# A change to a kernel

A Trainium2 kernel in raw Bass. Each change is traced through the code before it is run; then its result is given, and at the end why.

## The inputs

From the reference program:

~~~python
D_MODEL = 1024
BATCH = 1
SEQ = 256
DEPTH = 2
NORM_EPS = 1e-6
D_FF = 256 * ((8 * D_MODEL // 3 + 255) // 256)
CHUNK = 64
MIX_W = D_MODEL
M_DH = 64
M_W = MIX_W // 4
M_HEADS = M_W // M_DH
R_DH = 64
R_W = MIX_W // 4
R_HEADS = R_W // R_DH
ROPE_BASE = 10000.0
G_DH = 128
G_W = MIX_W - M_W - R_W
G_HEADS = G_W // G_DH
CONV_K = 4
IN_SIZES = (M_W, M_W, M_W, M_W, M_HEADS, M_HEADS,
            R_W, R_W, R_W, R_W,
            G_W, G_W, G_W, G_W, G_HEADS, G_HEADS)
IN_W = sum(IN_SIZES)
D_MIX = D_MODEL
GLA_HEADS = 4
GLA_WIDTH = D_MIX // 2
GLA_DV = GLA_WIDTH // GLA_HEADS
GLA_DK = GLA_DV // 2
GLA_GATE_RANK = 16
GLA_GATE_NORMALIZER = 16.0
SGU_WIDTH = D_MIX - GLA_WIDTH
SGU_GROUPS = 4
SGU_GROUP_DIM = SGU_WIDTH // SGU_GROUPS
SGU_WINDOW = 128
COL_Q = GLA_HEADS * GLA_DK
COL_K = GLA_HEADS * GLA_DK
COL_V = GLA_WIDTH
COL_R = GLA_WIDTH
COL_A = GLA_GATE_RANK
COL_SU = SGU_WIDTH
COL_SV = SGU_WIDTH
PEER_HEADS = 8
PEER_NKEYS = 128
PEER_TOPK = 16
PEER_DQ = 256
def setup_inputs(seed=0):
    out = dict(first_inputs(seed))
    for name, value in second_inputs(seed + 1).items():
        if name != "x":
            out[name + "_2"] = value
    return out
def setup_inputs(seed=0):
    import zlib
    import numpy as np
    out = dict(_drawn_inputs(seed))
    spreads = {}
    factors = {'m_i_bias': 64.0,
     'm_out_norm': 4.452,
     'r_out_norm': 4.469,
     'g_out_norm': 3.413,
     'ffn2_norm': 3.595,
     'b_gate_2': 4.482,
     'gla_norm_g_2': 7.229,
     'sgu_ln_g_2': 7.656,
     'sgu_ln_b_2': 18.335,
     'sgu_b_2': 17.37}
    for name, (base, spread) in spreads.items():
        noise = np.random.default_rng([zlib.crc32(name.encode()), seed]).standard_normal(out[name].shape)
        drawn = base * np.exp(spread * noise) if base else spread * noise
        out[name] = __import__('jax').numpy.asarray(drawn.astype(out[name].dtype))
    for name, factor in factors.items():
        out[name] = (out[name] * factor).astype(out[name].dtype)
    return out
~~~

## The kernel

This version passes the check below. Parts that the changes do not touch are left out, as marked.

~~~python
from contextlib import ExitStack
import numpy as np
import concourse.bass as bass
from concourse import mybir
F32 = mybir.dt.float32
U32 = mybir.dt.uint32
F32R = mybir.dt.float32r
F16 = mybir.dt.float16
ALU = mybir.AluOpType
ACT = mybir.ActivationFunctionType
AX_X = mybir.AxisListType.X
P = 128
D = 1024
T = 256
NB = T // P
DC = D // P
DEPTH = 2
# ... lines 18 to 40 left out
C_ID, C_TRI, C_ONE, C_IOTA = 0, 128, 256, 384
# ... lines 42 to 45 left out
P_ALOG = P_BIAS + 12
P_W16 = P_ALOG + 4
P_N = P_W16 + 128
# ... lines 49 to 51 left out
FFN_STAGES = [("xT", 8, 0), ("ffn", 2 * FT, 3 * FT)]
MIX1_STAGES = [("xT", 8, 0), ("small", 1, 0), ("gT", 1, 0), ("ttk", 4, 4), ("cums", 1, 0), ("ttv", 4, 4), ("rows", 1, 0), ("ksum", 1, 0),
# ... lines 54 to 63 left out
MIX2_STAGES = [("xT", 8, 0), ("small", 1, 0), ("logg", 1, 0), ("tt", 4, 4), ("tok", 0, 16), ("diag", 2, 0)]
MIX2_STAGES += [(f"lvl{n}", 2, 0) for n in range(LEVELS + 1)]
MIX2_STAGES += [("gla", 2, 0), ("yT0", 4, 0), ("sgu", 2, 0), ("yT1", 4, 0), ("wout", 0, 8)]
PEER_STAGES = [("xT", 8, 0), ("tt", 16, 16), ("score", 4, 0), ("U", U_FIRST, U_FIRST), ("selT", 1, 0),
# ... lines 68 to 70 left out
def plan():
    base, k, j, u = {}, 0, 0, 0
    parts = []
    for l in range(DEPTH):
        parts += [(f"ffn1{l}", FFN_STAGES), (f"mix1{l}", MIX1_STAGES), (f"ffn2{l}", FFN_STAGES)]
    for l in range(DEPTH):
        parts += [(f"mix2{l}", MIX2_STAGES), (f"peer{l}", PEER_STAGES)]
    for part, stages in parts:
# ... lines 79 to 85 left out
def build_program(nc, x, stream, consts, consts1, levels, p1, p2, swt, wa, wgu, rows1, rows2, rows3, out):
    ctx = ExitStack()
    with ctx:
        def sem(name):
            return ctx.enter_context(nc.semaphore(name))
        def at(name, place, shape, dt=F32):
            t = nc.alloc_sbuf_tensor_at(name, shape, dt, offset=SBUF_BASE + place)
            return t[tuple(slice(0, n) for n in shape)]
# ... lines 94 to 101 left out
        xcs = at("xsp", place, [P, DC, 2, T], F32R)
        xsp = xcs.rearrange("p c s t -> p s c t")
# ... lines 104 to 128 left out
        st = at("st", place, [P, 32])
        moments = st[:, 24:28].rearrange("p (b s) -> p b s", b=NB)
# ... lines 131 to 133 left out
        w16 = at("w16", place + 224, [P, 2, 128], F32R)
# ... lines 135 to 139 left out
        ident = cst[:, C_ID:C_ID + 128]
# ... lines 141 to 150 left out
                return a
            names = "abcd"[:len(shape)]
            return a.rearrange(f"p ({' '.join(names)}) -> p {' '.join(names)}",
                               **{m: s for m, s in zip(names, shape)})
        xs = area(NB, D)
        y = area(NB, D)
# ... lines 157 to 162 stand in the diff
        usum = xs[:, 0, 2 * T:3 * T]
        mark = used[0]
        cst1 = area(C_N1)
        pr1 = area(DEPTH, P_N)
        mqk = area(4, T)
        cin = area(12, T + 4)
# ... lines 169 to 219 left out
        TI = over(xs[:, 0:1, :], "p (a t) -> p a t", a=8, t=P)
        WI = over(xs[:, 1:2, :], "p (a t) -> p a t", a=8, t=P)
# ... lines 222 to 228 left out
        wa_sb = area(DC, 16)
# ... lines 230 to 254 left out
        job_done = sem("job_done")
# ... lines 256 to 258 left out
        first_in = sem("first_in")
        const_in = sem("const_in")
# ... lines 261 to 292 left out
        def ev(name):
            if name not in named:
                named[name] = sem(name)
            return named[name]
# ... lines 297 to 300 left out
        class Group:
            def __init__(self, part, name):
                self.k, self.j, self.u = BASE[part, name]
            def bank(self, q):
                return W[(self.k + q) % 4]
            def claim(self, pe, q, it=0):
                n = (self.k + q) // 4
                if n > 0:
                    pe.wait_ge(bank_free[(self.k + q) % 4], n + it)
            def ready(self, eng, q):
                eng.wait_ge(job_done, self.j + q + 1)
            def ready_unit(self, eng, i, it=0):
                eng.wait_ge(unit_done, self.u + i + 1 + it)
            def free(self, ins, q):
                ins.then_inc(bank_free[(self.k + q) % 4], 1)
            def freed(self, eng, q, it=0):
                eng.wait_ge(bank_free[(self.k + q) % 4], (self.k + q) // 4 + 1 + it)
            def unit(self, pe, i, it=0):
                n = self.u + i
                pe.wait_ge(low_done, n + 1 + it)
                return wsp[:, n % SPLIT, :, :]
        class Pairs(Group):
            def bank(self, c):
                return W[(self.k + c // 2) % 4][:, T * (c % 2):T * (c % 2) + T]
            def both(self, c):
                return W[(self.k + c // 2) % 4][:, :]
            def free(self, ins, c, n=1):
                ins.then_inc(bank_free[(self.k + c // 2) % 4], n)
            def freed(self, eng, c):
                eng.wait_ge(bank_free[(self.k + c // 2) % 4], (self.k + c // 2) // 4 + 1 + c % 2)
# ... lines 331 to 353 left out
            def upto(self, n):
                while self.next <= min(n, UNITS - 1):
                    self.one(self.next)
                    self.next += 1
# ... lines 358 to 372 left out
        def _(sp):
# ... lines 374 to 376 left out
            sp.dma_start(pr1[:, :, :], p1.rearrange("l p n -> p l n")).then_inc(first_in, 16)
# ... lines 378 to 451 left out
        def serve(pool, a, times=1):
            for _ in range(times):
                served[0] += 1
                pool.wait_ge(ev("square_ready"), served[0])
                pool.tensor_tensor(a, a, mhalf.broadcast_to(a.shape), ALU.pow).then_inc(ev("rsqrt_ready"), 1)
        def pool_mix1(pool, step, part, l):
            serve(pool, st[:, 2:3])
            serve(pool, st[:, 3:4])
# ... lines 460 to 470 left out
            pool.tensor_tensor(ro[:, :, :, 0, :], r4[0], r4[1], ALU.subtract)
# ... lines 472 to 480 left out
            for _ in range(2):
# ... lines 482 to 484 left out
        def _(pool):
# ... lines 486 to 492 left out
            for l in range(DEPTH):
                serve(pool, st[:, 2:3])
                serve(pool, st[:, 3:4])
                if l == 0:
                    pool.dma_start(masks, levels[LEVELS:2 * LEVELS].rearrange("n p t -> p n t")).then_inc(const_in, 16)
                    pool.dma_start(cst1, consts1).then_inc(const_in, 16)
                    pool.dma_start(pr2[:, :, :], p2.rearrange("l p n -> p l n")).then_inc(const_in, 16)
                    pool.wait_ge(const_in, 48)
                    load_rows(rows2[0, 0], rows2[0, 1])
                pool_mix1(pool, step, f"mix1{l}", l)
                serve(pool, st[:, 2:3])
                serve(pool, st[:, 3:4])
            h_added(pool, f"mix1{DEPTH - 1}")
            pool.dma_start(final_row, rows1.partition_broadcast(P)).then_inc(side_in, 16)
            serve(pool, st[:, 2:3])
            serve(pool, st[:, 3:4])
            serve(pool, moments[:, 0, 1:2])
            serve(pool, moments[:, 1, 1:2])
            for l in range(DEPTH):
# ... lines 512 to 519 left out
                for m in range(LEVELS + 1):
# ... lines 521 to 525 left out
                    pool.tensor_tensor(d4[:, :, 0:s], mid, b4[:, :, 0:s], ALU.subtract)
                    pool.tensor_tensor(d4[:, :, s:2 * s], b4[:, :, s:2 * s], mid, ALU.subtract)\
# ... lines 528 to 541 left out
                with pool.Fori(0, POOL_LOWS // RING) as it:
                    for n in range(first, first + RING):
                        pool.wait_ge(high_done, n + 1 + RING * it)
                        dst = wsp[:, n % SPLIT, :, :]
                        pool.tensor_tensor(dst[:, 1, :], ring[:, n % RING, :], dst[:, 0, :].bitcast(F32), ALU.subtract)                            .then_inc(low_done, 1)
# ... lines 547 to 565 left out
        def _(pe):
            PARTS = ((0, 0), (0, 1), (1, 0))
            def busy_bank(G, q, n):
                G.claim(pe, q)
                for _ in range(n):
                    pe.matmul(G.bank(q)[:, :], lhsT=xsp[:, 0, 6, 0:128],
                              rhs=xcs[:, 4, :, :].rearrange("p s t -> p (s t)"), start=True, stop=True)
            def product_unit(G, i, out_, it=0, x=None):
                w = G.unit(pe, i, it)
                for c in range(DC):
                    if x is not None:
                        x.freed(pe, c)
                    for n, (a, b) in enumerate(PARTS):
                        mm = pe.matmul(out_, lhsT=w[:, a, 128 * c:128 * c + 128], rhs=xsp[:, b, c, :],
                                       start=(c == 0 and n == 0), stop=(c == DC - 1 and n == 2))
                mm.then_inc(unit_done, 1)
            def wide_unit(G, i, out_, it=0, x=None):
                w = G.unit(pe, i, it)
                for c in range(DC):
                    if x is not None:
                        x.freed(pe, c)
                    pe.matmul(out_, lhsT=w[:, 0, 128 * c:128 * c + 128], rhs=xcs[:, c, :, :].rearrange("p s t -> p (s t)"),
                              start=(c == 0), stop=False)
# ... lines 589 to 594 stand in the diff
                    G.claim(pe, q)
                for _ in range(busy):
                    pe.matmul(G.both(6), lhsT=xsp[:, 0, 6, 0:128], rhs=xcs[:, 4, :, :].rearrange("p s t -> p (s t)"),
                              start=True, stop=True)
# ... lines 599 to 606 stand in the diff
                    for _ in range(6):
                        pe.matmul(ACC[0][:, :], lhsT=xsp[:, 0, 6, 0:128],
                                  rhs=xcs[:, 4, :, :].rearrange("p s t -> p (s t)"), start=True, stop=True)
# ... lines 610 to 617 stand in the diff
            def make_xT(part, src, name, count, first=0, n=DC, busy=0):
                G = Group(part, name)
                busy_bank(G, 3, busy)
                for q in range(n):
                    c = first + q
                    G.claim(pe, q)
                    if q == 0:
                        pe.wait_ge(ev(count[0]), count[1])
                    for b in range(NB):
                        mm = pe.transpose(G.bank(q)[:, 128 * b:128 * b + 128], src[:, b, 128 * c:128 * c + 128], ident)
                    mm.then_inc(job_done, 1)
                return G
            def down_unit(G, i, act, first, last, it=0):
                w = G.unit(pe, i, it)
                for b in range(NB):
# ... lines 633 to 635 left out
                        mm = pe.matmul(ACC[2 * b + n][:, :], lhsT=act[:, pa, 128 * b:128 * b + 128],
                                       rhs=w[:, pw, 512 * n:512 * n + 512],
                                       start=(first and m == 0), stop=(last and m == 2))
                        if last and m == 2 and n == 0:
                            mm.then_inc(ev("half_block"), 1)
                    if last and b == 0:
# ... lines 642 to 648 stand in the diff
                    for m in range(2):
                        G.claim(pe, 2 * t + m, it)
                        wide_unit(G, i + m, G.bank(2 * t + m)[:, :], 6 * it, X if t == 0 and m == 0 else None)
                def down(t, first, last, it=0):
                    pe.wait_ge(act_low, tiles + t + 1 + 2 * it)
                    down_unit(G, min(3 * t + 4, 3 * FT - 1), hsp[:, t % 2, :, :], first, last, 6 * it)
# ... lines 655 to 659 left out
                down(1, False, False)
                with pe.Fori(0, (FT - 4) // 2) as it:
                    for t in (3, 4):
                        gate_up(t, it)
                        down(t - 1, False, False, it)
                gate_up(FT - 1)
# ... lines 666 to 672 stand in the diff
                    for q in range(first, n):
                        G.claim(pe, q)
                        product_unit(G, q, G.bank(q)[:, 0:T])
                K = Group(part, "tok")
                def tokens(t):
                    g, i = t // 4, t % 4
                    if t == 0:
                        acc_claim(pe, part)
                    elif i == 0 and g >= 2:
                        pe.wait_ge(tok_taken, 8 * l + 2 * (g - 1))
                    w = K.unit(pe, t)
                    for cc in range(2):
                        c = 2 * i + cc
                        for b in range(NB):
                            for n, (px, pw) in enumerate(PARTS):
                                mm = pe.matmul(ACC[2 * (g % 2) + b][:, :], lhsT=xsp[:, px, c, 128 * b:128 * b + 128],
                                               rhs=w[:, pw, 512 * cc:512 * cc + 512],
                                               start=(c == 0 and n == 0), stop=(c == DC - 1 and n == 2))
                    mm.then_inc(unit_done, 1)
                G = Group(part, "small")
                G.claim(pe, 0)
                pe.wait_ge(ev("w16_low"), l + 1)
                for c in range(DC):
                    X.freed(pe, c)
                    for m, (px, pw) in enumerate(PARTS):
                        mm = pe.matmul(G.bank(0)[0:16, 0:T], lhsT=w16[:, pw, 16 * c:16 * c + 16], rhs=xsp[:, px, c, :],
                                       start=(c == 0 and m == 0), stop=(c == DC - 1 and m == 2))
                mm.then_inc(job_done, 1)
                R, G = G, Group(part, "gT")
                channels("ttk", 1)
                R.freed(pe, 0)
                G.claim(pe, 0)
                for b in range(NB):
                    mm = pe.transpose(G.bank(0)[:, 16 * b:16 * b + 16], rows8[0:16, 128 * b:128 * b + 128],
                                      ident[0:16, 0:16])
                mm.then_inc(job_done, 1)
                channels("ttk", 4, 1)
                G = Group(part, "cums")
                G.claim(pe, 0)
# ... lines 712 to 717 left out
                pe.matmul(o[:, 20:24], lhsT=ones, rhs=cg[:, 1, 4:8], start=True, stop=True).then_inc(job_done, 1)
                channels("ttv", 4)
                G = Group(part, "rows")
                G.claim(pe, 0)
                pe.wait_ge(ev("pk_ready"), l + 1)
                for b in range(NB):
                    mm = pe.transpose(G.bank(0)[0:8, 128 * b:128 * b + 128], pk[:, b, :], ident)
                mm.then_inc(job_done, 1)
                def head_sums(name, sq_):
                    G = Group(part, name)
                    G.claim(pe, 0)
# ... lines 729 to 732 left out
                    mm.then_inc(job_done, 1)
# ... lines 734 to 736 left out
                def spread(name, src, first, n):
                    G = Group(part, name)
                    for q in range(2):
                        G.claim(pe, q)
                        for i in range(2):
                            r = first + 2 * q + i
                            mm = pe.matmul(G.bank(q)[:, T * i:T * i + T],
                                           lhsT=ident[0:n, r:r + 1].to_broadcast([n, P]), rhs=src[0:n, :],
                                           start=True, stop=True)
                        mm.then_inc(job_done, 1)
# ... lines 747 to 750 left out
                G.claim(pe, 0)
                pe.wait_ge(ev("mrow_ready"), l + 1)
                for b in range(NB):
                    mm = pe.transpose(G.bank(0)[:, 4 * b:4 * b + 4], mrow[0:4, 128 * b:128 * b + 128], ident[0:4, 0:4])
                mm.then_inc(job_done, 1)
                G = Group(part, "brow")
                G.claim(pe, 0)
                pe.wait_ge(ev("brk_ready"), l + 1)
                for b in range(NB):
                    mm = pe.transpose(G.bank(0)[0:4, 128 * b:128 * b + 128], brk[:, b, :], ident)
                mm.then_inc(job_done, 1)
                def pair_products(name, first):
                    G = Group(part, name)
                    for q in range(2):
                        G.claim(pe, q)
                        for i in range(2):
                            for b in range(NB):
                                t = slice(128 * b, 128 * b + 128)
# ... lines 769 to 771 left out
                        mm.then_inc(job_done, 1)
# ... lines 773 to 780 left out
                for half in range(2):
                    bb.freed(pe, half)
                    inv0.claim(pe, half)
                    for m in range(4):
                        mm = pe.transpose(inv0.bank(half)[:, 128 * m:128 * m + 128], n8[:, 4 * half + m, :], ident)
                    mm.then_inc(job_done, 1)
# ... lines 787 to 789 left out
                def turn(n):
                    made = inv0 if n == 0 else Group(part, f"add{n}")
                    G = Group(part, f"turn{n}")
                    for half in range(2):
                        made.freed(pe, half)
                        G.claim(pe, half)
                        for m in range(4):
                            mm = pe.transpose(G.bank(half)[:, 128 * m:128 * m + 128], TI[:, 4 * half + m, :], ident)
                        mm.then_inc(job_done, 1)
                def mul(n):
                    made = inv0 if n == 1 else Group(part, f"add{n - 1}")
                    G = Group(part, f"mul{n}")
                    for half in range(2):
                        made.freed(pe, half)
                        G.claim(pe, half)
# ... lines 805 to 808 left out
                        mm.then_inc(job_done, 1)
                def add(n):
                    masked, turned, G = Group(part, f"mul{n}"), Group(part, f"turn{n - 1}"), Group(part, f"add{n}")
                    lhs, rhs = (WI, XI) if n < LEVELS - 1 else (XI, WI)
                    for half in range(2):
                        masked.freed(pe, half)
                        turned.freed(pe, half)
                        G.claim(pe, half)
# ... lines 817 to 820 left out
                        mm.then_inc(job_done, 1)
                def keys_values(n):
                    G = Group(part, f"gtr{n}")
                    for q in range(2):
                        i = 2 * n + q
                        G.claim(pe, q)
                        for b in range(NB):
                            t = slice(128 * b, 128 * b + 128)
                            pe.transpose(G.bank(q)[:, 128 * b:128 * b + 128], cT[:, 4 + i, t], ident)
                            mm = pe.transpose(G.bank(q)[:, 256 + 128 * b:384 + 128 * b], cT[:, 8 + i, t], ident)
                        mm.then_inc(job_done, 1)
                def head_scores(name, qk, q0, k0, pair):
# ... lines 833 to 835 left out
                    for b in range(NB):
                        for i in (2 * pair, 2 * pair + 1):
# ... lines 838 to 841 left out
                            else:
                                pe.matmul(G.bank(i)[:, 256:384], lhsT=kh[:, 128:256], rhs=qh[:, 128:256],
                                          start=True, stop=True).then_inc(job_done, 1)
                def head_out(name, p, v, n, of):
                    G, scores = Group(part, name), Group(part, of)
                    for b in range(NB):
# ... lines 848 to 855 left out
                        mm.then_inc(job_done, 1)
# ... lines 857 to 891 left out
                for q in range(4):
# ... lines 893 to 897 left out
                    mm.then_inc(job_done, 1)
# ... lines 899 to 911 left out
                def heads(name, pairs):
# ... lines 913 to 918 left out
                    mm.then_inc(job_done, 1)
# ... lines 920 to 952 left out
            def mix2(part, l):
                X = norm_xT(part, h, ("ln_first", 2 * l + 1), ("ln_ready", 2 * l + 1), 20 if l else 41, part)
# ... lines 955 to 962 left out
                mm.then_inc(job_done, 1)
                S, G, QK4 = G, Group(part, "logg"), Group(part, "tt")
                for q in range(4):
                    QK4.claim(pe, q)
                    product_unit(QK4, q, QK4.bank(q)[:, 0:T])
                    if q == 0:
# ... lines 969 to 974 left out
                        mm.then_inc(job_done, 1)
# ... lines 976 to 992 left out
                def diagonal():
# ... lines 994 to 998 left out
                    for m in range(2):
                        for b in range(NB):
                            for odd in range(2):
# ... lines 1002 to 1005 left out
                                if m and b:
                                    mm.then_inc(job_done, 1)
                def level_products(n):
# ... lines 1009 to 1012 left out
                    for m in range(2):
                        for b in range(NB if n < LEVELS else 1):
                            for odd in range(2):
# ... lines 1016 to 1023 left out
                                if m and (b or n == LEVELS):
                                    mm.then_inc(job_done, 1)
# ... lines 1026 to 1037 left out
                for b in range(NB):
# ... lines 1039 to 1045 left out
                    mm.then_inc(job_done, 1)
# ... lines 1047 to 1052 left out
                for b in range(NB):
# ... lines 1054 to 1057 left out
                    mm.then_inc(job_done, 1)
# ... lines 1059 to 1064 left out
                for c in range(4, 8):
                    Y1.freed(pe, c - 4)
                    down_unit(G, c, xsp[:, :, c, :], False, c == 7)
            def peer(part, l):
                X = norm_xT(part, h, ("ln_first", 2 * l + 2), ("ln_ready", 2 * l + 2), 20, part + "s")
                G = Group(part, "tt")
                for q in range(16):
                    G.claim(pe, q)
                    product_unit(G, q, G.bank(q)[:, 0:T], x=None if q else X)
# ... lines 1074 to 1076 left out
                for b in range(NB):
                    for i in range(PH):
# ... lines 1079 to 1081 left out
                        if b and i % 2 == 0:
                            G.claim(pe, i // 2)
# ... lines 1084 to 1087 left out
                        if b and i % 2:
                            mm.then_inc(job_done, 1)
                G = Group(part, "U")
                with pe.Fori(0, U_FIRST // UNITS_BODY) as it:
                    for q in range(UNITS_BODY):
                        G.claim(pe, q, it * (UNITS_BODY // 4))
                        product_unit(G, q, G.bank(q)[:, 0:T], it * UNITS_BODY)
                for q in range(U_FIRST // UNITS_BODY * UNITS_BODY, U_FIRST):
                    G.claim(pe, q)
                    product_unit(G, q, G.bank(q)[:, 0:T])
                G = Group(part, "selT")
                G.claim(pe, 0)
                pe.wait_ge(ev("sel_ready"), 3 * (l + 1))
                for s in range(3):
                    mm = pe.transpose(G.bank(0)[:, 128 * s:128 * s + 128], selv[:, 1, s, :], ident)
                mm.then_inc(job_done, 1)
                acc_claim(pe, part)
                U2 = Group(part, "U2")
                for q in range(U_FIRST, NKEYS):
                    U2.claim(pe, q - U_FIRST)
# ... lines 1108 to 1133 left out
            for l in range(DEPTH):
                ffn(f"ffn1{l}", 3 * l + 1, 2 * l * FT)
                mix1(f"mix1{l}", l)
                ffn(f"ffn2{l}", 3 * l + 3, (2 * l + 1) * FT)
# ... lines 1138 to 1141 left out
        def _(act):
            step = Chain(act, act_step)
            split = Splitter(act, True)
            def xsp_highs(part, name, gain, first=0, n=DC, dst=xsp):
# ... lines 1146 to 1151 left out
            def x_highs(part, gain):
                G = Pairs(part, "xT")
                for c in range(0, DC, 2):
                    G.ready(act, c + 1)
                    if gain is not None:
                        for d in (c, c + 1):
                            act.activation(xsp[:, 0, d, :], G.bank(d), ACT.Copy, scale=gain[:, d:d + 1]).then_inc(xsp_high, 1)
                    else:
                        act.activation(xsp[:, 0, c:c + 2, :], G.both(c).rearrange("p (c t) -> p c t", c=2), ACT.Copy)\
                           .then_inc(xsp_high, 2)
            def head_squares(G, q, d, waste, sums):
                for b in range(NB):
                    G.ready(act, q + b)
                    for i in range(4):
                        c = slice(d * i, d * i + d)
# ... lines 1167 to 1169 left out
            def squares(before=None):
                for b in range(NB):
                    for n in range(2):
                        if before is None:
                            act.wait_ge(x_in[b], 16)
                        elif n == 0:
                            act.wait_ge(ev("h_half"), NB * acc_use[before] + b + 1)
                        elif b == 0:
                            act.wait_ge(ev("h_first"), acc_use[before] + 1)
                        else:
                            h_added(act, before)
                        s = slice(512 * n, 512 * n + 512)
                        act.activation(xs[:, b, s], h[:, b, s], ACT.Square, scale=1.0 / 32,
                                       accum_out=st[:, 8 + 2 * b + n:9 + 2 * b + n]).then_inc(ev("sumsq_half"), 1)
            normed = [0]
            def ln_squares():
                for b in range(NB):
                    act.wait_ge(ev("mean_ready"), NB * normed[0] + b + 1)
                    act.activation(xs[:, b, :], h[:, b, :], ACT.Square, bias=moments[:, b, 0:1], accum_out=st[:, b:b + 1])\
                       .then_inc(ev("sumsq"), 1)
                normed[0] += 1
            def ffn(part, l, gain, before, tiles):
                squares(before)
                split.upto(Group(part, "ffn").u)
# ... lines 1194 to 1196 left out
                x_highs(part, pr1[:, l, gain:gain + 8])
                G = Group(part, "ffn")
# ... lines 1199 to 1218 left out
                        split.one(G.u + 3 * t + 2, it)
                        high(t, it)
                split.next = G.u + 3 * (FT - 1)
                split.upto(G.u + 3 * FT - 2)
                gate(FT - 1)
                split.upto(G.u + 3 * FT - 1)
# ... lines 1225 to 1233 stand in the diff
                    split.upto(G.u + q + 2)
                    G.ready_unit(act, q)
                    src = G.bank(q)[:, 0:T]
                    act.activation(cin[:, tile, 3:3 + T], src, ACT.Copy)
                    G.free(act.activation(cT[:, tile, :], src, ACT.Copy,
                                          scale=pr1[:, l, P_CONV + 4 * tile + 3:P_CONV + 4 * tile + 4]), q)
# ... lines 1240 to 1246 left out
                for q in range(4):
                    channel("ttk", q, 4 + q)
                    if q == 0:
# ... lines 1250 to 1252 left out
                        act.activation(nea, pr1[:, l, P_ALOG:P_ALOG + 4], ACT.Exp)
# ... lines 1254 to 1301 left out
                def taken(g):
                    K.ready_unit(act, 4 * g + 3)
                    for b in range(NB):
# ... lines 1305 to 1307 left out
                        elif g == 1:
                            act.activation(vaug[:, b, :, 0:64], o[:, 0:256].rearrange("p (h d) -> p h d", h=4), ACT.Copy)
                            ins = act.activation(tok[:, b, 0:256], o[:, 256:512], ACT.Sigmoid)
                        elif g == 2:
# ... lines 1312 to 1376 left out
                def out_squares(b):
                    G = Group(part, f"out{b}")
                    G.ready(act, 0)
                    for i in range(4):
                        c = slice(128 * i, 128 * i + 128)
# ... lines 1382 to 1385 left out
                xsp_highs(part, "yT0", pr1[:, l, P_Y:P_Y + 8], 0, 4)
# ... lines 1387 to 1391 left out
                xsp_highs(part, "yT1", pr1[:, l, P_Y:P_Y + 8], 4, 4)
                split.upto(Group(part, "wout1").u + 5)
            def mix2(part, l):
                act.wait_ge(ev("wa_in"), 16 * (l + 1))
                act.activation(w16[:, 0, :], wa_sb.rearrange("p c n -> p (c n)"), ACT.Copy).then_inc(ev("wa_high"), 1)
# ... lines 1397 to 1440 left out
                split.upto(Group(part, "wout").u + DC + 1)
# ... lines 1442 to 1515 left out
            for l in range(DEPTH):
                ffn(f"ffn1{l}", l, P_FFN1, f"ffn2{l - 1}" if l else None, 2 * l * FT)
                mix1(f"mix1{l}", l)
                ffn(f"ffn2{l}", l, P_FFN2, f"mix1{l}", (2 * l + 1) * FT)
            squares(f"ffn2{DEPTH - 1}")
# ... lines 1521 to 1525 left out
        def _(dve):
            step = Chain(dve, dve_step)
            ts, tt, stt = dve.tensor_scalar, dve.tensor_tensor, dve.scalar_tensor_tensor
            split = Splitter(dve, False)
            lows = [0]
            def xsp_lows(part, name, gain, first=0, n=DC, dst=xsp):
                G = Group(part, name)
                for q in range(n):
# ... lines 1534 to 1536 left out
                    G.free(stt(dst[:, 1, c, :], G.bank(q)[:, 0:T], 1.0 if gain is None else gain[:, c:c + 1],
                               dst[:, 0, c, :].bitcast(F32), ALU.mult, ALU.subtract), q)
            def x_lows(part, gain):
                G = Pairs(part, "xT")
                for c in range(0, DC, 2):
                    lows[0] += 2
                    dve.wait_ge(xsp_high, lows[0])
                    if gain is not None:
                        for d in (c, c + 1):
                            G.free(stt(xsp[:, 1, d, :], G.bank(d), gain[:, d:d + 1], xsp[:, 0, d, :].bitcast(F32),
                                       ALU.mult, ALU.subtract), d)
                    else:
                        G.free(tt(xsp[:, 1, c:c + 2, :], G.both(c).rearrange("p (c t) -> p c t", c=2),
                                  xsp[:, 0, c:c + 2, :].bitcast(F32), ALU.subtract), c, 2)
# ... lines 1551 to 1557 left out
            def rms_scale():
                for b in range(NB):
                    root[0] += 1
                    dve.wait_ge(ev("sumsq_half"), 2 * root[0])
                    ts(st[:, 2 + b:3 + b], st[:, 8 + 2 * b:9 + 2 * b], st[:, 9 + 2 * b:10 + 2 * b], EPS1, ALU.add, ALU.add)\
                        .then_inc(ev("square_ready"), 1)
            def scaled():
                asked[0] += 1
# ... lines 1566 to 1585 stand in the diff
                G, i = last
                if b == 0:
                    blocks[0] += 1
                for n in range(2):
                    if n == 0:
                        dve.wait_ge(ev("half_block"), NB * (blocks[0] - 1) + b + 1)
                    elif b == 0:
# ... lines 1593 to 1596 left out
                    if sums:
                        ins = stt(hs, hs, scale_h, ACC[2 * b + n][:, :], ALU.mult, ALU.add,
                                  accum_out=st[:, 4 + 2 * b + n:5 + 2 * b + n])
# ... lines 1600 to 1608 left out
            def ffn(part, l, gain, tiles):
                rms(part, pr1[:, l, gain:gain + 8])
                G = Group(part, "ffn")
# ... lines 1612 to 1626 left out
                def low(t, it=0):
                    dve.wait_ge(prod_done, tiles + t + 1 + 2 * it)
                    dve.wait_ge(act_high, tiles + t + 1 + 2 * it)
                    tt(hsp[:, t % 2, 1, :], prod[:, t % 2, :], hsp[:, t % 2, 0, :].bitcast(F32), ALU.subtract)\
# ... lines 1631 to 1643 left out
                        up(t, it)
                        low(t, it)
                split.next = G.u + 3 * (FT - 1)
                split.upto(G.u + 3 * FT - 2)
                gate_sum(FT - 1)
                split.upto(G.u + 3 * FT - 1)
# ... lines 1650 to 1655 stand in the diff
                for b in range(NB):
                    summed[0] += 1
                    dve.wait_ge(ev("head_sums"), summed[0])
                    ts(ss[:, b, :], ss[:, b, :], 1.0 / d, eps, ALU.mult, ALU.add).then_inc(ev("square_ready"), 1)
                for b in range(NB):
                    w, o, g, y_ = (a.rearrange("p (h d) -> p h d", h=4)
# ... lines 1662 to 1668 left out
            def mix1(part, l):
                rms(part, pr1[:, l, P_MIX:P_MIX + 8])
                dve.memset(cin[:, :, 0:3], 0.0)
                step(dve.memset(vaug[:, :, :, 64:65], 1.0))
                split.upto(Group(part, "ttk").u + 2)
# ... lines 1674 to 1676 left out
                tt(g16[:, :, 0:12], o[:, :, 0:12],
                   pr1[:, l, P_BIAS:P_BIAS + 12].unsqueeze(1).broadcast_to([P, NB, 12]), ALU.add)
# ... lines 1679 to 1681 left out
                split.upto(Group(part, "ttk").u + 3)
                dve.wait_ge(ev("gate_ln"), l + 1)
                stt(cg[:, :, 0:4], g16[:, :, 4:8], 0.0, lsg[:, 2, :, 0:4], ALU.min, ALU.subtract)
# ... lines 1685 to 1687 left out
                def conv(name, q, tile):
                    G = Group(part, name)
                    split.upto(G.u + q + (3 if name in ("ttk", "ttv") else 2))
                    G.freed(dve, q)
                    for tap in range(3):
                        w = pr1[:, l, P_CONV + 4 * tile + tap:P_CONV + 4 * tile + tap + 1]
# ... lines 1694 to 1697 left out
                conv("ttk", 0, 4)
                dve.wait_ge(ev("beta_exp"), l + 1)
                step(ts(bet, bet, 1.0, None, ALU.add))
                dve.reciprocal(bet, bet).then_inc(ev("beta_ready"), 1)
                for q in range(1, 4):
                    conv("ttk", q, 4 + q)
# ... lines 1704 to 1708 left out
                tt(el, gl, cs[:, :, 4:8], ALU.subtract).then_inc(ev("gcols_ready"), 1)
                tt(pk[:, :, 0:4], g16[:, :, 0:4], cs[:, :, 0:4], ALU.subtract)
# ... lines 1711 to 1720 left out
                def rsqrt_sums(name, dst, scale):
# ... lines 1722 to 1725 left out
                    ts(dst, dst, scale, scale * EPS1, ALU.mult, ALU.add).then_inc(ev("square_ready"), 1)
# ... lines 1727 to 1734 left out
                for q in range(2):
                    G.ready(dve, q)
                    dve.wait_ge(ev("egb_ready"), 4 * l + 2 * q + 2)
                    for i in range(2):
                        for b in range(NB):
                            a = 2 * q + i
                            ins = ts(dec[:, a, b, :], G.bank(q)[:, T * i + 128 * b:T * i + 128 * b + 128],
                                     pk[:, b, 4 + a:5 + a], 0.0, ALU.subtract, ALU.min)
# ... lines 1743 to 1779 left out
                def halves(name):
                    G = Group(part, name)
                    for half in range(2):
                        G.ready(dve, half)
                        yield G, half, G.bank(half)[:, :].rearrange("p (a t) -> p a t", a=4), slice(4 * half, 4 * half + 4)
# ... lines 1785 to 1787 left out
                def subtract(n):
                    buf = TI if n < LEVELS - 1 else WI
                    for G, half, o, a in halves(f"add{n}"):
                        if n == LEVELS - 1:
                            Group(part, "turn5").freed(dve, half)
                        G.free(tt(buf[:, a, :], buf[:, a, :], o, ALU.subtract), half)
                split.upto(K.u + 2)
                for G, half, o, a in halves("inv0"):
                    step(tt(XI[:, a, :], o, lvl(0).unsqueeze(1).broadcast_to([P, 4, P]), ALU.mult))
                    G.free(tt(TI[:, a, :], ident.unsqueeze(1).broadcast_to([P, 4, P]), XI[:, a, :], ALU.subtract), half)
# ... lines 1798 to 1801 left out
                subtract(1)
                G = Group(part, "bM")
                for q in range(2):
                    G.ready(dve, q)
                    for i in range(2):
                        a = 2 * q + i
                        ts(ew[:, a, 0:256], G.bank(q)[:, T * i:T * i + T], pk[:, 0, a:a + 1], 0.0,
                           ALU.subtract, ALU.max)
                        ins = ts(ew[:, a, 256:384], G.bank(q)[:, T * i + 128:T * i + T], pk[:, 1, a:a + 1], 0.0,
                                 ALU.subtract, ALU.max)
# ... lines 1812 to 1859 left out
                ts(ssm, ssm, 1.0 / 64, EPS1, ALU.mult, ALU.add).then_inc(ev("square_ready"), 1)
# ... lines 1861 to 1878 left out
                for b in range(NB):
                    summed[0] += 1
                    dve.wait_ge(ev("head_sums"), summed[0])
                    ts(ssq[:, b, :], ssq[:, b, :], 1.0 / 128, EPS1, ALU.mult, ALU.add).then_inc(ev("square_ready"), 1)
# ... lines 1883 to 1898 left out
            def layer_norm(n, part=None, last=None):
# ... lines 1900 to 1916 left out
                if part is None:
                    dve.memset(st[:, 31:32], 0.0).then_inc(side_free, 1)
# ... lines 1919 to 1941 left out
                dve.memset(st[:, 31:32], 0.0).then_inc(rows_free, 1)
                dve.memset(st[:, 30:31], 0.0).then_inc(ev("ln_ready"), 1)
            def mix2(part, l):
# ... lines 1945 to 2005 left out
                dve.tensor_copy(st[:, 29:30], ident[:, 0:1]).then_inc(ev("at_ready"), 1)
# ... lines 2007 to 2023 left out
                ts(bag[:, :, 1:2], bag[:, :, 1:2], EPS2, None, ALU.add).then_inc(ev("square_ready"), 1)
# ... lines 2025 to 2033 left out
                dve.memset(st[:, 31:32], 0.0).then_inc(rows_free, 1)
# ... lines 2035 to 2050 left out
                dve.memset(st[:, 30:31], 0.0).then_inc(ev("y_ready"), 1)
# ... lines 2052 to 2063 left out
            def peer(part, l):
# ... lines 2065 to 2144 left out
                dve.memset(st[:, 31:32], 0.0).then_inc(acc_free, 1)
# ... lines 2146 to 2220 left out
                def low(j, it=0):
                    dve.wait_ge(act_high, it * 12 + (TILES + NKEYS * l + j + 1))
                    tt(hsp[:, j % 2, 1, :], arena[:, bass.ds(it * (12 * T) + j * T, T)],
                       hsp[:, j % 2, 0, :].bitcast(F32), ALU.subtract).then_inc(act_low, 1)
# ... lines 2225 to 2248 left out
                dve.memset(st[:, 31:32], 0.0).then_inc(side_free, 1)
# ... lines 2250 to 2296 left out
def lay_out(v):
    units = np.empty((UNITS, P, 1024), np.float32)
    first = {n: u for n, (_, _, u) in BASE.items()}
    def put(part, name, a, i=0, step=1):
        u = first[part, name] + i
        units[u:u + step * (len(a) - 1) + 1:step] = a
    def ffn(part, gate, up, down):
# ... lines 2304 to 2374 left out
~~~

## The check

Each version is built for the chip and then run in the instruction-level simulator with its race detector on. The run must end, and the outputs must be finite and agree with the reference within bounds. A version can fail by a data race, a semaphore race, a deadlock, NaN or inf, wrong values, a read of memory that it has not written, or a refusal by the build. The simulator fills memory that was never written with NaN and refuses most reads of bytes that still belong to an earlier tile.

## Change 1, to the kernel above

~~~diff
--- before.py
+++ after.py
@@ -157,6 +157,7 @@
         sil = area(2, T)
         prod = area(2, T)
         masks = area(LEVELS, P)
+        diag = y[:, :, 0:P]
         def lvl(n):
             return masks[:, n, :]
         gsum = xs[:, 0, 0:2 * T].rearrange("p (a t) -> p a t", a=2)
@@ -589,6 +590,21 @@
                     mm = pe.matmul(out_[:, 0:T], lhsT=w[:, 1, 128 * c:128 * c + 128], rhs=xsp[:, 0, c, :],
                                    start=False, stop=(c == DC - 1))
                 mm.then_inc(unit_done, 1)
+            def scaled_xT(part, n, busy):
+                G = Pairs(part, "xT")
+                for q in range(4):
+                    G.claim(pe, q)
+                for _ in range(busy):
+                    pe.matmul(G.both(6), lhsT=xsp[:, 0, 6, 0:128], rhs=xcs[:, 4, :, :].rearrange("p s t -> p (s t)"),
+                              start=True, stop=True)
+                for b in range(NB):
+                    pe.wait_ge(ev("diag_ready"), 2 * n + b + 1)
+                    for c in range(DC):
+                        mm = pe.matmul(G.bank(c)[:, 128 * b:128 * b + 128], lhsT=h[:, b, 128 * c:128 * c + 128],
+                                       rhs=diag[:, b, :], start=True, stop=True)
+                        if b == 1:
+                            mm.then_inc(job_done, 1)
+                return G
             def norm_xT(part, src, first, second, busy, between=None):
                 G = Pairs(part, "xT")
                 for q in range(4):
@@ -599,8 +615,6 @@
                 for c in range(DC):
                     if c == 0:
                         pe.wait_ge(ev(first[0]), first[1])
-                    elif c == DC // 2 and first[0] == "xs_ready":
-                        pe.wait_ge(ev(first[0]), first[1] + 1)
                     pe.transpose(G.bank(c)[:, 0:128], src[:, 0, 128 * c:128 * c + 128], ident)
                 if between is not None:
                     acc_claim(pe, between)
@@ -610,8 +624,6 @@
                 for c in range(DC):
                     if c == 0:
                         pe.wait_ge(ev(second[0]), second[1])
-                    elif c == DC // 2 and second[0] == "xs_ready":
-                        pe.wait_ge(ev(second[0]), second[1] + 1)
                     pe.transpose(G.bank(c)[:, 128:256], src[:, 1, 128 * c:128 * c + 128], ident)\
                       .then_inc(job_done, 1)
                 return G
@@ -642,7 +654,7 @@
                         mm.then_inc(ev("first_block"), 1)
                 mm.then_inc(unit_done, 1)
             def ffn(part, n, tiles):
-                X = norm_xT(part, xs, ("xs_ready", 4 * n - 3), ("xs_ready", 4 * n - 1), 9 if n > 1 else 0)
+                X = scaled_xT(part, n - 1, 9 if n > 1 else 0)
                 G = Group(part, "ffn")
                 def gate_up(t, it=0):
                     i = 3 * t - 1 if t else 0
@@ -666,7 +678,7 @@
                 down(FT - 2, False, False)
                 down(FT - 1, False, True)
             def mix1(part, l):
-                X = norm_xT(part, xs, ("xs_ready", 12 * l + 5), ("xs_ready", 12 * l + 7), 9)
+                X = scaled_xT(part, 3 * l + 1, 9)
                 pe.wait_ge(const_in, 48)
                 def channels(name, n, first=0):
                     G = Group(part, name)
@@ -1225,9 +1237,9 @@
                 high(FT - 1)
                 split.upto(G.u + 3 * FT + 1)
             def mix1(part, l):
-                squares(f"ffn1{l}")
                 act.wait_ge(const_in, 48)
                 act.activation(w16[:, 0, :], pr1[:, l, P_W16:P_W16 + 128], ACT.Copy).then_inc(ev("w16_high"), 1)
+                squares(f"ffn1{l}")
                 x_highs(part, pr1[:, l, P_MIX:P_MIX + 8])
                 def channel(name, q, tile):
                     G = Group(part, name)
@@ -1566,20 +1578,12 @@
                 dve.wait_ge(ev("rsqrt_ready"), asked[0])
             def rms(part, gain):
                 rms_scale()
-                for b in range(NB):
-                    scaled()
-                    for n in range(2):
-                        s = slice(512 * n, 512 * n + 512)
-                        ts(xs[:, b, s], h[:, b, s], st[:, 2 + b:3 + b], None, ALU.mult).then_inc(ev("xs_ready"), 1)
-                if part[0:3] == "mix":
-                    l = int(part[-1])
-                    dve.wait_ge(const_in, 48)
-                    dve.wait_ge(ev("w16_high"), l + 1)
-                    tt(w16[:, 1, :], pr1[:, l, P_W16:P_W16 + 128], w16[:, 0, :].bitcast(F32), ALU.subtract)\
-                        .then_inc(ev("w16_low"), 1)
-                split.upto(Group(part, "ttk" if part[0:3] == "mix" else "ffn").u + 1)
                 if part == "ffn10":
                     dve.wait_ge(first_in, 32)
+                for b in range(NB):
+                    scaled()
+                    ts(diag[:, b, :], ident, st[:, 2 + b:3 + b], None, ALU.mult).then_inc(ev("diag_ready"), 1)
+                split.upto(Group(part, "ttk" if part[0:3] == "mix" else "ffn").u + 1)
                 x_lows(part, gain)
             blocks = [0]
             def add_block(b, last, scale_acc, scale_h, sums=False):
@@ -1650,6 +1654,11 @@
                 up(FT - 1)
                 low(FT - 1)
                 split.upto(G.u + 3 * FT)
+                if part[0:4] == "ffn1":
+                    dve.wait_ge(const_in, 48)
+                    dve.wait_ge(ev("w16_high"), l + 1)
+                    tt(w16[:, 1, :], pr1[:, l, P_W16:P_W16 + 128], w16[:, 0, :].bitcast(F32), ALU.subtract)\
+                        .then_inc(ev("w16_low"), 1)
                 add_to_h(part, (G, 3 * FT - 1), 0.5, 1.0)
             summed = [0]
             def head_norms(G, q, d, eps, dst, gate, buf, ss):
~~~

### Trace

1. Hunks in order.
   - `diag = y[:, :, 0:P]`: a new name over the first 128 columns of each block of `y`, fp32 [128, 2, 128].
   - `scaled_xT`: PE claims four `W` banks, waits on `diag_ready`, multiplies `h` by `diag`, increments `job_done`.
   - `norm_xT`: two `xs_ready` branches are removed.
   - PE `ffn` and `mix1` call `scaled_xT` with index `n - 1` and `3 * l + 1`.
   - ACT `mix1`: the `w16_high` activation moves ahead of `squares`.
   - DVE `rms`: the `xs` scaling goes, `diag` writes arrive, `first_in` moves earlier, the `w16` low part leaves.
   - DVE `ffn`: for `ffn1`, the `w16` low part now stands before `add_to_h`.

2. Is the product the scaled transpose? PE computes `lhsT.T @ rhs`. With `lhsT=h[:, b, 128c:128c+128]` and `rhs=diag[:, b, :]`, output row m, column n is the sum over k of h[k, 128c+m]·diag[k, n]. DVE writes `ts(diag[:, b, :], ident, st[:, 2 + b:3 + b], None, ALU.mult)`, so diag[k, n] is zero off the diagonal and holds token k's factor on it. The output is h[n, 128c+m]·scale[n], which the transposes of scaled `xs` gave. Off-diagonal zeros meet finite `h`. Operands are fp32 SBUF [128, 128] and the output is fp32 PSUM; the `cums` product with `lhsT=ones, rhs=cg[...]` has the same form.

3. Does `start=True` destroy neighbours in a shared bank? `Pairs.bank(c)` puts c=0 and c=1 in the two 256-column halves of one bank, and b picks 128 columns inside. Trip b=0, c=0 writes columns 0–127; c=1 writes 256–383; b=1, c=0 writes 128–255; the last, c=7, writes 384–511 of the fourth bank. The Trainium skill's PSUM page says that `first_mm` clears written bits over the bank and quadrants, not data. No product accumulates onto an earlier one, so all four pieces survive.

4. Do the job counts match? Only b=1 increments, eight times for c=0..7, the figure `("xT", 8, 0)` declares. ACT waits `G.ready(act, c + 1)`: for c=0 two jobs, for c=6 all eight. When job c+1 arrives, both blocks of both halves of that pair are written, since b=0 came earlier and PE matmuls complete in program order. PE then moves to other banks. The busy products write `G.both(6)` before the real ones overwrite it on the same queue.

5. Are the `diag_ready` thresholds right? Each `rms` increments twice. Order is ffn10, mix10, ffn20, ffn11, mix11, ffn21. PE gets 3l from `ffn1` (3l+1−1), 3l+1 from `mix1`, 3l+2 from `ffn2` (3l+3−1): 0,1,2,3,4,5. The waits are 1 and 2 on the first call, 7 and 8 for ffn11, 11 and 12 on the last. All increments come from DVE in program order.

6. Who writes `h`, `ident` and the factor before they are read?
   - First call: ACT waits `x_in[b]`, squares `h`, increments `sumsq_half`; DVE waits `2 * root[0]`, increments `square_ready`; Pool computes the power and increments `rsqrt_ready`; DVE waits in `scaled()`, writes `diag`, increments. PE's read of block b is therefore behind that block's DMA.
   - Later calls read `h` that DVE itself wrote and ACT waited for through `h_half`, `h_first` or `h_added`.
   - `ident` is in `cst`, now read by DVE; the wait for `first_in, 32` stands before the loop, not after it. The load lines are left out except `pr1`'s 16, so a second 16 covering `cst` fits but is not shown.

7. Can `h` be overwritten while PE reads it? The next DVE write waits on `half_block`, attached to matmuls issued after these on PE. In-order completion closes it. `x_lows` also waits on `xsp_high`, whose last increments ACT posts after all eight jobs.

8. Does the new use of `y` collide? `diag` is dead once the eight jobs complete. DVE leaves `x_lows` only after that, and ACT and Pool work on mixer data follows PE jobs later than `xT`. In the other direction, `y` from `mix1` is consumed by the transposes for `yT0` and `yT1` before the output product is complete, and DVE adds that product to `h` before the next `rms`. Old `diag` reads precede the next write likewise. Overlays of `y` in the unseen allocations would obey the same phase boundaries; an overlay written early is not shown.

9. Does dropping the `xs` writes remove an order that something needed? `xs` remains ACT's scratch for squares, and `gsum`, `usum`, `TI` and `WI` lie over it. Their writers come after DVE's waits for all `sumsq_half`, or after products depending on them. The next `squares` waits for `h` of the finished part. No other printed line waits on `xs_ready`.

10. Can the moved `w16` work form a cycle? DVE at the end of `ffn1` waits `w16_high` at l+1, then does `add_to_h`; ACT's `squares` in `mix1` waits for that `add_to_h`. Had the activation stayed behind `squares`, each would wait on the other. The diff puts it first: ACT ends `ffn` with `split.upto(G.u + 3 * FT + 1)`, waits `const_in, 48`, writes `w16[:, 0, :]`, then squares. That last split may need a slot released by PE. DVE has already done `low(FT - 1)` and `split.upto(G.u + 3 * FT)`, so PE can finish units through 3FT−1 without `add_to_h`. Slot reuse needs unit 3FT+1−`SPLIT`, at most 3FT−1 for two or more slots. No cycle forms.

11. Does `const_in` arrive? Pool issues the three loads after two `serve` calls for ffn10, both fed by `rms_scale`. DVE reaches its new wait much later. Full count 48 covers all three.

12. Is `w16` reused safely for l=1? PE read it in `small` of mix10, and `mix11`'s parts are written after the whole of that mixer and one more part, near the end of ffn11. DVE reads the high half behind `w16_high`, writes the low half and increments `w16_low`; PE waits l+1.

13. Weighing: the riskiest items are the swap of waits between ACT and DVE, closed by placing the activation before `squares`, and `diag` inside `y`, closed by the eight-job wait and the phase order. Left-out overlays or a reuse of the name `diag_ready` are residual risks only. The forecast is that the version passes.

Verdict before the run: it passes the check (chance of passing: 84 in 100).

### Result

The version passed the check.

## Why change 1 passed

A near version failed with a data race:

~~~text
RaceCondition: Single-core race (core 0)
READ(cst_64) without proper synchronization with prior op WRITE(cst_64) that updates first_in to 16, but this READ only waited on first_in >= 0. The prior op is SDMA packets on HWDGE queue of SP (qSPDynamicHW) engines 0,1,2,3,4,5,6,7,8,9,10,11,12,13,14,15 (#2 on engine 0).
Prior Instruction I-87 :  SP DMACopy out=[dt.float32@cst_64_set:[[512, 128], [1, 512]]] in=[dt.float32@in_consts_set:[[512, 128], [1, 512]]] queue=qSPDynamicHW mode=Copy oob_is_err=True cce_op=AluOpType.bypass single_packet=False ant_dge_precooked=True  update:S[first_in]+=16
[cut]
~~~

From that version to this one:

~~~diff
--- before.py
+++ after.py
@@ -1579,10 +1579,10 @@
             def rms(part, gain):
                 rms_scale()
+                if part == "ffn10":
+                    dve.wait_ge(first_in, 32)
                 for b in range(NB):
                     scaled()
                     ts(diag[:, b, :], ident, st[:, 2 + b:3 + b], None, ALU.mult).then_inc(ev("diag_ready"), 1)
                 split.upto(Group(part, "ttk" if part[0:3] == "mix" else "ffn").u + 1)
-                if part == "ffn10":
-                    dve.wait_ge(first_in, 32)
                 x_lows(part, gain)
             blocks = [0]
~~~

The riskiest new access is DVE's read of `ident` in `ts(diag[:, b, :], ident, st[:, 2 + b:3 + b], None, ALU.mult)`. `ident` is the first 128 columns of `cst`, which a DMA fills. Before the change, the scaling loop in `rms` read only `h` and `st`. The wait `dve.wait_ge(first_in, 32)` could therefore stand after that loop, ahead of `x_lows`, which reads the gain.

The near version kept that position. Its message names I-87, the SP DMA that writes `cst_64` and raises `first_in` to 16, and a read that "only waited on first_in >= 0". The reader's id is cut, but the only printed read of `cst` between the two positions of the wait is the `diag` write in `ffn10`. The waits in `scaled()` lead back to `x_in` through ACT and Pool, not to the constants.

Moving the wait above the loop orders the read behind both 16s: I-87's and that of `pr1`. The rule comes from the message: a read must be synchronized with the DMA that wrote its bytes, here by a wait on that DMA's semaphore. The Trainium skill's DMA page agrees that landing is known only at the full increment. Later parts need no new wait, because DVE has already passed this one.

The other place is `w16`: its activation now stands before `squares` on ACT, so DVE's wait on `w16_high` does not depend on the `add_to_h` that follows it.

On a chip. No chip run of this version is shown, and a pass in the simulator leaves that open.

The trace in hindsight. The forecast was right. Step 6 decided it: it noted that DVE now reads `ident` and that the wait on `first_in` "stands before the loop, not after it".



Step 6 left open whether the second 16 of `first_in` comes from the `cst` load, whose line is left out; I-87 settles that. Step 8 rested partly on left-out mixer lines for other users of `y`. Step 10 rested on the left-out part of the `Splitter` body, of which only `upto` is printed. The pass shows that neither faulted in the simulator.

To carry over. When a change makes an engine read a DMA-loaded constant earlier than before, check that its wait on that load's semaphore, at the full count, precedes the new read; a wait placed for a later reader does not cover it.
